# A change to a kernel

A Trainium2 kernel in raw Bass. Each change is traced through the code before it is run; then its result is given, and at the end why.

## The inputs

From the reference program:

~~~python
D_MODEL = 1024
BATCH = 1
SEQ = 256
DEPTH = 1
MEM_LEN = 256
HEAD_DIM = 64
LRU_WIDTH = D_MODEL // 2
LRU_BLOCKS = 8
LRU_BLOCK_W = LRU_WIDTH // LRU_BLOCKS
CONV_W = 4
LRU_C = 8.0
MOBA_HEADS = 4
MOBA_WIDTH = MOBA_HEADS * HEAD_DIM
MOBA_BLOCK = 256
MOBA_TOPK = 3
Q_CHUNK = 128
MEM_HEADS = 4
MEM_WIDTH = MEM_HEADS * HEAD_DIM
MIX_WIDTH = LRU_WIDTH + MOBA_WIDTH + MEM_WIDTH
IN_WIDTH = 2 * LRU_WIDTH + 3 * MOBA_WIDTH + MEM_WIDTH
D_FF = ((8 * D_MODEL // 3 + 127) // 128) * 128
NORM_EPS = 1e-6
DEPTH_2 = 2
CHUNK = 64
Q_BLOCK = 128
EPS = 1e-6
MAX_OFFSET = 4096
HG_HEADS = 4
HG_DK = 128
HG_DV = 128
HG_WIDTH = HG_HEADS * HG_DV
MLA_HEADS = 8
MLA_NOPE = 64
MLA_ROPE = 32
MLA_V = 64
MLA_Q_LORA = 384
MLA_KV_LORA = 256
MLA_DQK = MLA_NOPE + MLA_ROPE
MLA_WIDTH = MLA_HEADS * MLA_V
ROPE_BASE = 10000.0
N_EXPERTS = 16
N_GROUPS = 4
EXPERTS_PER_GROUP = N_EXPERTS // N_GROUPS
TOPK_GROUPS = 1
TOP_K = 2
D_EXPERT = 512
IN_COLS = int(sum(IN_SIZES))
_drawn_inputs = setup_inputs
def setup_inputs(seed=0):
    out = dict(first_inputs(seed))
    for name, value in second_inputs(seed + 1).items():
        if name != "x":
            out[name + "_2"] = value
    return out
def setup_inputs(seed=0):
    import zlib
    import numpy as np
    out = dict(_drawn_inputs(seed))
    spreads = {}
    factors = {'ffn1_norm': 3.167,
     'mix_norm': 4.784,
     'mem_norm': 8.0,
     'lru_a_b': 27.211,
     'lru_x_b': 21.348,
     'moba_q_norm': 6.528,
     'moba_k_norm': 4.124,
     'mem_q_norm': 5.165,
     'mem_k_norm': 8.0,
     'ffn2_norm': 3.191,
     'norm1_g_2': 4.068,
     'hg_lb_logits_2': 4.631,
     'hg_norm_g_2': 29.069,
     'q_norm_g_2': 21.704,
     'kv_norm_g_2': 19.268,
     'final_g_2': 8.724,
     'lru_conv_b': 3.359,
     'norm2_g_2': 8.0,
     'router_bias_2': 8.0}
    for name, (base, spread) in spreads.items():
        noise = np.random.default_rng([zlib.crc32(name.encode()), seed]).standard_normal(out[name].shape)
        drawn = base * np.exp(spread * noise) if base else spread * noise
        out[name] = __import__('jax').numpy.asarray(drawn.astype(out[name].dtype))
    for name, factor in factors.items():
        out[name] = (out[name] * factor).astype(out[name].dtype)
    return out
~~~

## The kernel

This version passes the check below. Parts that the changes do not touch are left out, as marked.

~~~python
from contextlib import ExitStack
import numpy as np
import concourse.bass as bass
from concourse import mybir
F32 = mybir.dt.float32
F32R = mybir.dt.float32r
I32 = mybir.dt.int32
U8 = mybir.dt.uint8
ALU = mybir.AluOpType
ACT = mybir.ActivationFunctionType
AX = mybir.AxisListType
P = 128
# ... lines 13 to 55 left out
def build(nc, a):
    ctx = ExitStack()
    with ctx:
# ... lines 59 to 62 left out
        bank = [ctx.enter_context(nc.psum_tensor(f"bank{i}", [P, 512], F32)) for i in range(8)]
# ... lines 64 to 74 left out
        ones = sb("ones", [P, P])
# ... lines 76 to 86 left out
        level_mask = sb("level_mask", [P, 8, P])
# ... lines 88 to 226 left out
        before = view(24096, P)
# ... lines 228 to 232 left out
        fin = level_mask[:, :, :].rearrange("p a b -> p (a b)")
# ... lines 234 to 491 left out
        def _(pool):
# ... lines 493 to 512 left out
            ins.then_inc(s["patterns"], 1)
# ... lines 514 to 545 left out
            pool.memset(level_mask[:, 0:7, :], 0.0)
# ... lines 547 to 549 left out
            for n, L in enumerate(LEVELS[:-1]):
                upper.append(level_mask[:, n, :].rearrange("p (m two c) -> p m two c", two=2, c=L)[:, :, 1, :])
# ... lines 552 to 560 left out
            link(pool.memset(level_mask[:, 7, :], 0.0))
            pool.affine_select(out=level_mask[:, 7, :], in_=level_mask[:, 7, :], compare_op=ALU.not_equal, fill=1.0,
                               base=0, pattern=[[-1, P]], channel_multiplier=1).then_inc(s["patterns"], 1)
# ... lines 564 to 578 left out
        def _(act):
# ... lines 580 to 599 left out
            def norm(between=None, behind=None):
                A(stat[:, 5, 31:32], ones[:, 0:1], ACT.Sqrt)
# ... lines 602 to 820 left out
            A(stat[:, 5, 31:32], ones[:, 0:1], ACT.Sqrt)
# ... lines 822 to 1052 left out
        def _(pe):
# ... lines 1054 to 1352 left out
                                             start=first and hl == 0, stop=last and hl == 1)
                        else:
                            for c in range(2):
                                ins = mm(acc[2 * t + c][:, :], put_narrow[c * HALF:(c + 1) * HALF, t * P:(t + 1) * P],
                                         ye_half[c * HALF:(c + 1) * HALF, :], start=first, stop=last)
                    ins.then_inc(s["scattered"], 1)
                def turn_hidden(e, i=0):
                    pe.wait_ge(s["m_prod"], TURN * i + (NE * l + e + 1))
                    for j in range(slots_of(e) // QUART):
                        ins = tr(bank[4][:, j * P:(j + 1) * P], hid[:, j * P:(j + 1) * P], ident[:, :])
                    ins.then_inc(s["m_hidT"], 1)
                def spread(b):
                    for n in range(4):
                        if b:
                            pe.wait_ge(s["pos_out"], 8 * l + n + 1)
                        for ee in range(2):
                            ins = mm(bank[n][:, ee * SEQ:(ee + 1) * SEQ], sel_r[0:NE, 8 * b + 2 * n + ee, :], posT[0:NE, :],
                                     start=True, stop=True)
                        ins.then_inc(s["pos_bc"], 1)
                def gate_up(e, i=0):
                    pe.wait_ge(s["w_slot"], TURN * i + (NE * l + e + 1))
                    rows("g0", e, bank[4], 0, i)
                    rows("g1", e, bank[4], 1, i)
                    rows("u1", e, bank[5], 1, i)
                def expert(e, i=0):
                    rows("u0", e, bank[5], 0, i)
                    weights(e, i)
                    down(e - 1, i)
                    gate_up(e, i)
                    scatter(e - 1, i)
                    turn_hidden(e, i)
                gather()
                pe.wait_ge(s["xg_act"], (KC // 2) * l + 1)
                weights(0)
                pe.wait_ge(s["xg_act"], (KC // 2) * (l + 1))
                order_rows(l, bank[6])
                pe.wait_ge(s["xg_dve"], (KC // 2) * l + 1)
                rows("u0", 0, bank[5], 0)
                gate_up(0)
                pe.wait_ge(s["routed"], 3 * l + 2)
                for t in range(T):
                    tr(bank[0][0:NE, t * P:(t + 1) * P], slot_no[:, t * NE:(t + 1) * NE], ident[:, :])
                    ins = tr(bank[0][0:NE, SEQ + t * P:SEQ + (t + 1) * P], rt[:, 15, t * NE:(t + 1) * NE], ident[:, :])
                ins.then_inc(s["pos_turned"], 1)
                pe.wait_ge(s["posT"], 4 * l + 3)
                for t in range(T):
                    ins = mm(bank[7][:, t * NE:(t + 1) * NE], combT_sparse[:, t * P:(t + 1) * P], turned_order[0:NE, :],
                             start=True, stop=True)
                ins.then_inc(s["pos_turned"], 1)
                spread(0)
                turn_hidden(0)
                spread(1)
                down(0)
                rows("u0", 1, bank[5], 0)
                pe.wait_ge(s["posT"], 4 * (l + 1))
                weights(1)
                gate_up(1)
                pe.wait_ge(s["pos_out"], 8 * l + 8)
                scatter(0, first=True)
                turn_hidden(1)
                with pe.Fori(0, (NE - 4) // TURN) as i:
                    for e in (2, 3, 4):
                        expert(e, i)
                expert(14)
                expert(15)
                down(NE - 1)
                scatter(NE - 1, last=True)
                pe.wait_ge(s["scattered"], NE * (l + 1))
                pe.sem_inc(s["acc_quarter"], 1)
            def ada_sums(l, out):
                pe.wait_ge(s["ada_sum"], ADA_OPS * (l + 1))
                for n, (row, half) in enumerate((4 * q + r, half) for q in range(3) for half in range(2) for r in range(4)):
                    g = 32 * (row % 4)
                    m = 2 * row + half
                    ins = mm(out[g:g + 32, half * FB:(half + 1) * FB], row_pick[:, 12 - row:44 - row], ada_cols(m),
                             start=n < 4, stop=n >= 16, skip_group_check=True)
                ins.then_inc(s["ada_turned"], 1)
            def ada_turn(l, out):
                pe.wait_ge(s["ada_rows"], l + 1)
                pe.wait_ge(s["small_in"], 1)
# ... lines 1433 to 1441 stand in the diff
                    ins = mm(out[half][:, :], ones[:, :], diag[:, 4 * half:4 * half + 4, :], start=True, stop=True)
                ins.then_inc(s["gate_bc"], 1)
            pe.wait_ge(s["ident"], 1)
            turn(range(2))
            pe.wait_ge(s["rows_in"], 16 * (N_ROW_DMA - N_ROW_HW))
            pe.wait_ge(s["rows_in_hw"], 16 * N_ROW_HW)
            for t in range(2):
                tr(bank[0][:, t * P:(t + 1) * P], prow[:, t, :], ident[:, :])
            for l in range(LAYERS):
                ins = tr(bank[1][:, l * 48:(l + 1) * 48], abrow[0:48, l, :], ident[0:48, 0:48])
            ins.then_inc(s["prowT"], 1)
            turn(range(2, KC))
            n1 = DFF // FB
            ffn("ffn1", n1, 0, 0)
            pe.wait_ge(s["product"], n1)
            turn_memory()
            pe.wait_ge(s["x"], 2)
            ada_sums(0, bank[0])
            mem_product("mem_kv0", bank[1])
            pe.wait_ge(s["x"], 4)
            mem_product("mem_kv1", bank[2])
            turn()
            by_feature("w_in0", bank[3], hT_lo, turned=1)
            by_feature("w_in1", bank[4], hT_lo)
            by_feature("w_in2", bank[5], hT_lo)
            by_feature("w_in3", bank[6], hT_lo)
            by_token("w_in4", bank[7], hT_lo)
            pe.wait_ge(s["qk_in"], 1)
            by_token("w_in5", bank[1], hT_lo)
            pe.wait_ge(s["v_out"], 1)
            by_token("w_in6", bank[2], hT_lo)
            pe.wait_ge(s["xl"], 1)
            by_token("w_in7", bank[3], hT_lo)
            pe.wait_ge(s["small_loads"], SMALL_IN)
            pe.wait_ge(s["mix_step_dve"], MIX_STEP["lru_xb"])
            pe.wait_ge(s["xl"], 2)
            pe.wait_ge(s["v_out"], 2)
            pe.wait_ge(s["qk_in"], 2)
            for g in range(2):
                for c in range(LC):
                    ins = mm(bank[2 + 2 * g + c // 2][:, (c % 2) * SEQ:(c % 2 + 1) * SEQ], lru_w_all[:, g, c, :],
                             xb[:, c, :], start=True, stop=True)
            ins.then_inc(s["lru_gates"], 1)
            pe.wait_ge(s["mix_step_dve"], MIX_STEP["qkn"])
            pe.wait_ge(s["lru_ri"], 1)
            rows_ = xn[:, :, :].rearrange("p t d -> p (t d)")
            for w in range(4):
                for pair in range(2):
                    for t in range(T):
                        ins = tr(QK_BANK[w][:, pair * SEQ + t * P:pair * SEQ + (t + 1) * P],
                                 rows_[:, w * 512 + t * 256 + pair * P:w * 512 + t * 256 + (pair + 1) * P], ident[:, :])
            ins.then_inc(s["qkT"], 1)
            pe.wait_ge(s["qk_act"], 1)
            pe.wait_ge(s["mix_step_dve"], MIX_STEP["qk_dve"])
            for att in range(2):
                for t in range(T):
                    keys = P if att == 0 and t == 0 else SEQ
                    for par in range(2):
                        if att and t and par:
                            pe.wait_ge(s["att_bank"], 1)
                        for pair in range(2):
                            ins = mm(S_BANK[att][2 * t + par][:, pair * keys:(pair + 1) * keys],
                                     qkT[par * HD:(par + 1) * HD, 2 * att, pair, t * P:(t + 1) * P],
                                     qkT[par * HD:(par + 1) * HD, 2 * att + 1, pair, 0:keys], start=True, stop=True)
                    ins.then_inc(s["att_s"], 1)
            pe.wait_ge(s["att_p"], 1)
            for c in range(12):
                h, (t, kb) = c // 3, ((0, 0), (1, 0), (1, 1))[c % 3]
                ins = tr(PT_BANK[0][c // 4][:, (c % 4) * P:(c % 4 + 1) * P], att_p[:, 2 * h + t, kb * P:(kb + 1) * P], ident[:, :])
            ins.then_inc(s["att_pT"], 1)
            pe.wait_ge(s["att_p"], 2)
            for h in range(4):
                for t in range(T):
                    for kb in range(T):
                        ins = tr(PT_BANK[1][h][:, kb * SEQ + t * P:kb * SEQ + (t + 1) * P],
                                 att_p[:, 8 + 2 * h + t, kb * P:(kb + 1) * P], ident[:, :])
            ins.then_inc(s["att_pT"], 1)
            pe.wait_ge(s["moba_pT_out"], 1)
            for h in range(4):
                o = (h % 2) * HD
                out = PT_BANK[0][0][o:o + HD, (h // 2) * SEQ:(h // 2 + 1) * SEQ]
                mm(out, v2[:, 0, 0, h * HD:(h + 1) * HD], moba_pT[:, 3 * h * P:(3 * h + 2) * P], start=True, stop=False)
                ins = mm(out[:, P:SEQ], v2[:, 0, 1, h * HD:(h + 1) * HD], moba_pT[:, (3 * h + 2) * P:(3 * h + 3) * P], start=False, stop=True)
            ins.then_inc(s["att_pv"], 1)
            pe.wait_ge(s["mix_step_dve"], MIX_STEP["mem_pT_out"])
            for h in range(4):
                for kb in range(T):
                    o = (h % 2) * HD
                    ins = mm(PT_BANK[1][0][o:o + HD, (h // 2) * SEQ:(h // 2 + 1) * SEQ],
                             v2[:, 1, kb, h * HD:(h + 1) * HD], mem_pT[:, h, kb, :], start=kb == 0, stop=kb == T - 1)
            ins.then_inc(s["att_pv"], 1)
            pe.wait_ge(s["mix_heads"], 1)
            for n in (2, 3, 0, 1):
                if n == 0:
# ... lines 1536 to 1546 stand in the diff
                if l == 0:
                    ada_sums(1, bank[3])
                by_feature(f"proj6.{l}", bank[2], hT_lo_l)
                if l == 0:
                    ada_turn(1, bank[7])
                by_feature(f"proj7.{l}", bank[3], hT_lo_l)
                by_feature(f"proj2.{l}", bank[4], hT_lo_l)
                by_feature(f"proj3.{l}", bank[5], hT_lo_l)
                by_token(f"proj4.{l}", bank[6], hT_lo_l)
                pe.wait_ge(s["mod"], 2)
                by_token(f"proj5.{l}", bank[7], hT_lo_l)
                pe.wait_ge(s["h_act"], 3 * l + 1)
                by_token(f"misc0.{l}", bank[0], hT_lo_l)
                by_token(f"misc1.{l}", bank[1], hT_lo_l)
                pe.wait_ge(s["h_act"], 3 * l + 2)
                by_token(f"misc2.{l}", bank[2], hT_lo_l)
                by_token(f"gates0.{l}", bank[3], hT_lo_l)
                pe.wait_ge(s["latents"], run)
                for k in range(5):
                    for t in range(T):
                        ins = tr(bank[k // 2][:, (k % 2) * SEQ + t * P:(k % 2) * SEQ + (t + 1) * P],
                                 misc[:, t, k * P:(k + 1) * P], ident[:, :])
                ins.then_inc(s["cT"], 1)
                pe.wait_ge(s["cT_out"], 2 * l + 1)
                pe.wait_ge(s["h_act"], 3 * l + 3)
                pe.wait_ge(s["h_dve"], 3 * l + 3)
                for n in range(2):
                    pos = place[f"q_up{n}.{l}"]
                    landed(pos)
                    w = slot_view(pos, 3 * QL)
                    for t in range(T):
                        for k in range(3):
                            ins = mm(bank[4 + 2 * n + t][:, 0:QL], cT[:, k, t * P:(t + 1) * P], w[:, k, :],
                                     start=k == 0, stop=k == 2)
                    ins.then_inc(tiles_used, 1)
                pe.wait_ge(s["gates"], 8 * l + 1)
                pos = place[f"kv_up.{l}"]
                rows_product(pos, cT[:, 3:5, :], bank[0:4], True, True)
                pe.wait_ge(s["cT_out"], 2 * run)
                pe.wait_ge(s["rope"], 2 * run)
                def mla_turn(half, src, event):
                    for h in range(4 * half, 4 * half + 4):
                        for t in range(T):
                            ins = tr(T_BANK[h % 4 // 2][0:DQK, (h % 2) * SEQ + t * P:(h % 2) * SEQ + (t + 1) * P],
                                     src[:, t, h, :], ident[:, :])
                    ins.then_inc(s[event], 1)
                def mla_scores(part):
                    for h in (range(MH), range(4), range(4, MH))[part]:
                        t, keys = (1, SEQ) if part else (0, P)
                        at = (h % 4 if part else h) * keys
                        ins = mm(T_BANK[at // 512][:, at % 512:at % 512 + keys], qT96[0:DQK, h, t * P:(t + 1) * P],
                                 kT96[h // 4][0:DQK, h % 4, 0:keys], start=True, stop=True)
                    ins.then_inc(s["mla_s"], 1)
                def second_pT(half, out):
                    for n in range(8):
                        ins = tr(out[n // 4][:, (n % 4) * P:(n % 4 + 1) * P],
                                 p_second[:, 4 * half + n // 2, (n % 2) * P:(n % 2 + 1) * P], ident[:, :])
                    ins.then_inc(s["mla_pT"], 1)
                def mla(n):
                    if n < 2:
                        if n:
                            pe.wait_ge(s["mla_qk"], 4 * l + 1)
                        mla_turn(n, q96, "mla_turned")
                    elif n < 4:
                        if n == 2:
                            pe.wait_ge(s["mla_qk"], 4 * l + 2)
                        else:
                            pe.wait_ge(s["mla_qk"], 4 * l + 3)
                        mla_turn(n - 2, k96, "mla_turned")
                    elif n < 7:
                        if n == 4:
                            pe.wait_ge(s["mla_qk"], 4 * l + 4)
                        else:
                            pe.wait_ge(s["mla_max"], 3 * l + n - 4)
                        mla_scores(n - 4)
                    else:
                        pe.wait_ge(s["mla_max"], 3 * l + 3)
                        pe.wait_ge(s["mla_p"], 3 * l + 1)
                        for h in range(MH):
                            ins = tr(T_BANK[h // 4][:, (h % 4) * P:(h % 4 + 1) * P], p_first[:, h, :], ident[:, :])
# ... lines 1627 to 1638 left out
                        pe.wait_ge(s["level_added"], 9 * l + n)
                        left = right = hy[:, :].rearrange("p (h s) -> p h s", h=HGH)
                    for t in range(T):
                        for h in range(HGH):
                            ins = mm(bank[4 + t][:, h * P:(h + 1) * P], left[:, h, t * P:(t + 1) * P],
                                     right[:, h, t * P:(t + 1) * P], start=True, stop=True)
                    ins.then_inc(s["level"], 1)
                    mla(n)
                pe.wait_ge(s["gates"], 8 * l + 7)
                pe.wait_ge(s["mla_p"], 3 * l + 2)
                second_pT(0, P_BANK)
                pe.wait_ge(s["hy"], 8 * l + 8)
                pe.wait_ge(s["level_added"], 9 * l + 8)
                y = hy[:, :].rearrange("p (h s) -> p h s", h=HGH)
                for h in range(HGH):
                    ins = mm(bank[4][:, h * P:(h + 1) * P], y[:, h, 0:P], y[:, h, P:SEQ], start=True, stop=True)
                ins.then_inc(s["level"], 1)
                pe.wait_ge(s["pT_act"], 2 * l + 1)
                pe.wait_ge(s["mla_p"], 3 * l + 3)
                second_pT(1, T_BANK)
                pe.wait_ge(s["level_added"], 9 * l + 9)
                vh_ = vh[:, :, :].rearrange("p t (h c) -> p t h c", h=HGH)
                for h in range(HGH):
                    mm(bank[4][:, h * P:(h + 1) * P], attT[:, 0, h, :], vh_[:, 0, h, :], start=True, stop=True)
                for h in range(HGH):
                    mm(bank[5][:, h * P:(h + 1) * P], attT[:, 1, h, :], vh_[:, 1, h, :], start=True, stop=False)
                    ins = mm(bank[5][:, h * P:(h + 1) * P], attT[:, 2, h, :], vh_[:, 0, h, :], start=False, stop=True)
                ins.then_inc(s["hg_o"], 1)
                pe.wait_ge(s["gates"], 8 * l + 8)
                pe.wait_ge(s["pT_act"], 2 * l + 2)
                pe.wait_ge(s["pT_dve"], run)
                for h in range(MH):
                    o, at = (h % 2) * MV, (h // 2 % 2) * SEQ
                    out = bank[h // 4][o:o + MV, at:at + SEQ]
                    mm(out[:, 0:P], vm[:, 0, h, :], pT_first[:, h, :], start=True, stop=True)
                    for kb in range(T):
                        ins = mm(out[:, P:SEQ], vm[:, kb, h, :], pT_second[:, h, kb, :], start=kb == 0, stop=kb == T - 1)
                ins.then_inc(s["mla_pv"], 1)
                pe.wait_ge(s["ymT_lo"], run)
                for n in range(2):
                    rows_parts(f"br_b{n}.{l}", [z[:, 2 * n:2 * n + 2, :] for z in ymT_parts], bank[4:8], n == 0, n == 1)
                    if n == 0:
                        pe.wait_ge(s["oa_rows"], run)
                        for h in range(HGH):
                            for t in range(T):
                                ins = tr(bank[2 + h // 2][:, (h % 2) * SEQ + t * P:(h % 2) * SEQ + (t + 1) * P],
                                         oa[:, t, h * P:(h + 1) * P], ident[:, :])
                        ins.then_inc(s["oaT"], 1)
                pe.wait_ge(s["oaT_lo"], run)
                for n in range(2):
                    rows_parts(f"br_a{n}.{l}", [z[:, 2 * n:2 * n + 2, :] for z in oaT_parts], acc, n == 0, n == 1,
                               "br_half" if n else None)
                for t in range(T):
                    pe.wait_ge(s["merged"], T * l + t + 1)
                    for k in range(KC):
                        ins = tr(bank[4 + k // 2][:, (k % 2) * SEQ + t * P:(k % 2) * SEQ + (t + 1) * P],
                                 merged[:, t, k * P:(k + 1) * P], ident[:, :])
                        if t and k % 2:
                            ins.then_inc(s["mergedT"], 1)
                for n in range(4):
                    pe.wait_ge(s["mT_dve"], 4 * l + n + 1)
                    rows_parts(f"w_out{n}.{l}", [z[:, 2 * n:2 * n + 2, :] for z in mT_parts], acc, n == 0, n == 3,
                               by_quarter=n == 3)
                    if n == 1:
                        pe.wait_ge(s["mT_dve"], 4 * l + 3)
                        for k in range(4):
                            for g in range(4):
                                mm(bank[6][32 * g:32 * g + 32, 4 * k:4 * k + 4], ident[:, k::4], modc[:, l, 24 + g:40:4],
                                   start=True, stop=True)
                        gate_rows(2 * l + 1, bank[4:6])
                pe.wait_ge(s["x"], 14 + 8 * l)
                gate_rows(2 * l + 2, bank[0:2])
                turn(by_row=True)
                have_hT(6 + 2 * l)
                pe.wait_ge(s["small_loads"], SMALL_IN)
                for k in range(KC):
                    g = 32 * (k % 4)
                    ins = mm(bank[3][g:g + 32, 0:SEQ], router[:, k, :], hT[:, k, :], start=k < 4, stop=k >= 4, skip_group_check=True)
                ins.then_inc(s["logit_groups"], 1)
                pe.wait_ge(s["logit_rows"], run)
# ... lines 1719 to 1725 stand in the diff
                pe.wait_ge(s["gbc"], 2 * l + 2)
                twice = member[:, 0:NE].unsqueeze(1).broadcast_to([P, 2, NE])
                mm(bank[1][:, NE:3 * NE].rearrange("p (a e) -> p a e", a=2), ones[:, :], twice, start=True, stop=False,
                   skip_group_check=True)
# ... lines 1730 to 1736 stand in the diff
                with pe.If(fits_):
                    sparse(l)
                with pe.Else():
                    order_rows(l, bank[3])
                    for t in range(T):
                        ins = tr(bank[2][0:NE, t * P:(t + 1) * P], rt[:, 15, t * NE:(t + 1) * NE], ident[:, :])
                    ins.then_inc(s[f"full_pe.{l}"], 1)
                    pe.wait_ge(s[f"full_dve.{l}"], 1)
                    for e in range(NE):
                        ins = mm(bank[e // 2][:, (e % 2) * SEQ:(e % 2 + 1) * SEQ], sel[0:NE, e, :], combT[:, :],
                                 start=True, stop=True)
                    ins.then_inc(s[f"full_pe.{l}"], 1)
                    pe.wait_ge(s[f"full_act.{l}"], 1)
                    pe.wait_ge(s[f"full_dve.{l}"], 2)
                    every_token(l)
                    pe.sem_inc(s["acc_quarter"], 4)
                    if l < LAYERS - 1:
                        for name, n in SLOT_COUNTS["pe"]:
                            pe.sem_inc(s[name], n)
        @block.vector
        def _(v):
            done = [0]
            def link(ins):
                done[0] += 1
                ins.then_inc(s["dve_chain"], 1)
                v.wait_ge(s["dve_chain"], done[0])
            ts, tt, stt, cp = v.tensor_scalar, v.tensor_tensor, v.scalar_tensor_tensor, v.tensor_copy
            M, AD = ALU.mult, ALU.add
            def used(name):
                v.wait_ge(tiles_used, place[name] + 1)
            roots = [0]
            def inverse_root(n, width, meanwhile=None):
                roots[0] += 1
                ts(stat[:, 1, 0:n], stat[:, 0, 0:n], 1.0 / width, EPS, M, AD).then_inc(s["ms"], 1)
                if meanwhile:
                    meanwhile()
                v.wait_ge(s["root"], roots[0])
                link(v.reciprocal(stat[:, 3, 0:n], stat[:, 2, 0:n]))
                link(tt(stat[:, 6, 0:n], stat[:, 3, 0:n], stat[:, 3, 0:n], M))
                link(tt(stat[:, 6, 0:n], stat[:, 6, 0:n], stat[:, 1, 0:n], M))
                link(ts(stat[:, 6, 0:n], stat[:, 6, 0:n], -0.5, 1.5, M, AD))
                link(tt(stat[:, 3, 0:n], stat[:, 3, 0:n], stat[:, 6, 0:n], M))
            squares = [0]
            invs = [0]
            by_row = lambda z: z.rearrange("p t (h q k) -> p (t h) q k", h=2, k=4)
            as_rows = lambda z: z.rearrange("p t (h k q) -> p (t h) q k", h=2, k=4)
            def mean_square(t):
                squares[0] += 1
                roots[0] += 1
                v.wait_ge(s["sq"], 2 * squares[0])
                stt(stat[:, 2, t:t + 1], stat[:, 0, t:t + 1], EPS, stat[:, 1, t:t + 1], AD, AD).then_inc(s["ms"], 1)
            def scale_of(t):
                ms, root, inv, fix = [stat[:, n, t:t + 1] for n in (2, 3, 4, 6)]
                v.wait_ge(s["root"], roots[0])
                link(v.reciprocal(inv, root))
                link(stt(fix, inv, inv, ms, M, M))
                link(ts(fix, fix, -0.5, 1.5, M, AD))
                invs[0] += 1
                tt(inv, inv, fix, M).then_inc(s["inv"], 1)
                v.wait_ge(s["inv"], invs[0])
                c = slice(0, 512)
                ts(xn[:, t, c], x[:, t, c], inv, None, M).then_inc(s["xn"], 1)
            def both_scales():
                scale_of(0)
                mean_square(1)
                scale_of(1)
            def normalise(src, dst):
                for t in range(T):
                    ins = v.tensor_tensor_reduce(dst[:, t, :], src[:, t, :], src[:, t, :], 1.0, 0.0, M, AD,
                                                 stat[:, 0, t:t + 1])
                link(ins)
                inverse_root(T, D)
                for t in range(T):
                    ins = ts(dst[:, t, :], src[:, t, :], stat[:, 3, t:t + 1], None, M)
                return ins
            def turn(run, dst, scale, bias):
                for k in range(KC - 2, KC):
                    if k % 2 == 0:
                        v.wait_ge(s["xnT"], 4 * (run - 1) + k // 2 + 1)
                    src = bank[4 + k // 2][:, (k % 2) * SEQ:(k % 2 + 1) * SEQ]
# ... lines 1817 to 2062 left out
            def rope_angles():
                v.wait_ge(s["patterns"], 2)
# ... lines 2065 to 2086 left out
            v.memset(ones[:, :], 1.0)
# ... lines 2088 to 2240 left out
            v.wait_ge(s["patterns"], 2)
            for l in range(LAYERS):
# ... lines 2243 to 2338 left out
                def add_level(n, mask):
                    v.wait_ge(s["level"], 9 * l + n + 1)
                    m = level_mask[:, mask, :].unsqueeze(1).broadcast_to([P, HGH, P])
                    here = level_mask[:, mask, :].bitcast(I32).unsqueeze(1).broadcast_to([P, HGH, P])
# ... lines 2343 to 2514 left out
                link(v.tensor_tensor_scan(off_f[:, 0, :], ones[:, 0:NE], count, 0.0, M, AD))
# ... lines 2516 to 2588 left out
~~~

## The check

Each version is built for the chip and then run in the instruction-level simulator with its race detector on. The run must end, and the outputs must be finite and agree with the reference within bounds. A version can fail by a data race, a semaphore race, a deadlock, NaN or inf, wrong values, a read of memory that it has not written, or a refusal by the build. The simulator fills memory that was never written with NaN and refuses most reads of bytes that still belong to an earlier tile.

## Change 1, to the kernel above

~~~diff
--- before.py
+++ after.py
@@ -1433,9 +1433,9 @@
                 for q in range(4):
                     ins = mm(out[:, 12 * q:12 * q + 12], ada_rows[:, q * P:(q + 1) * P], group_sum[:, 0:12], start=True, stop=True)
                 ins.then_inc(s["ada_turned"], 1)
-            def keep_clock(n):
+            def keep_clock(n, moving=level_mask[:, 0:4, :]):
                 for _ in range(n):
-                    mm(bank[7][:, :], ones[:, :], x[:, 0, 0:512], start=True, stop=True)
+                    mm(bank[7][:, :], ones[:, :], moving, start=True, stop=True)
             def gate_rows(run, out):
                 pe.wait_ge(s["diag"], run)
                 for half in range(2):
@@ -1536,11 +1536,13 @@
                     pe.wait_ge(s["mix_step_dve"], MIX_STEP["mix_lru"])
                 rows_product(place[f"w_out{n}"], mixT[:, 2 * n:2 * n + 2, :], MIX_ACC, n == 2, n == 1, by_quarter=n == 1)
             ada_turn(0, bank[0])
+            keep_clock(1)
             turn()
             pe.wait_ge(s["mod"], 1)
             ffn("ffn2", n1, n1, 2)
             for l in range(LAYERS):
                 run = l + 1
+                keep_clock(5 if l else 2)
                 turn()
                 by_feature(f"proj0.{l}", bank[0], hT_lo_l, turned=3 + l)
                 by_feature(f"proj1.{l}", bank[1], hT_lo_l)
@@ -1719,7 +1721,7 @@
                 for t in range(T):
                     ins = mm(bank[2][:, t * NE:(t + 1) * NE], small_a[:, 0, t * P:(t + 1) * P], group_sum[:, :], start=True, stop=True)
                 ins.then_inc(s["logits"], 1)
-                keep_clock(3)
+                keep_clock(3, x[:, 0, 0:512])
                 pe.wait_ge(s["member"], run)
                 pe.wait_ge(s["slot_patterns"], run)
                 member = rt[:, 14, :]
@@ -1730,7 +1732,7 @@
                 mm(bank[1][:, 0:2 * NE], before, member, start=False, stop=False, skip_group_check=True)
                 mm(bank[1][:, 2 * NE:3 * NE], ones[:, :], member[:, NE:2 * NE], start=False, stop=True, skip_group_check=True)\
                     .then_inc(s["counts"], 1)
-                keep_clock(4)
+                keep_clock(4, x[:, 0, 0:512])
                 pe.wait_ge(s["fits"], run)
                 pe.wait_ge(s["combine"], run)
                 fits_ = pe.value_load(fits[0:1, 0:1], min_val=0, max_val=1)
~~~

### Trace

1. The hunks in order.
   - Hunk 1: `keep_clock` gains `moving=level_mask[:, 0:4, :]` in place of the fixed `x[:, 0, 0:512]`. It writes `bank[7]` and reads `ones`.
   - Hunk 2: `keep_clock(1)` after `ada_turn(0, bank[0])`, and `keep_clock(5 if l else 2)` at the head of each layer before `turn()`. Both read `level_mask` and write bank 7.
   - Hunks 3 and 4: the old calls pass `x[:, 0, 0:512]` explicitly, so their operands are unchanged.

2. Shape and legality. `level_mask` is `[P, 8, P]`, so `[:, 0:4, :]` is 4 x 128 = 512 moving columns, and `bank[7][:, :]` is `[P, 512]` F32, which is 2 KiB, one bank. The output is 2-D against a 3-D moving operand; `mm(out[half][:, :], ones[:, :], diag[:, 4 * half:4 * half + 4, :], ...)` has that same form. The default argument is evaluated when `def keep_clock` runs, and `level_mask` is allocated near the top. Legal.

3. Who writes `level_mask[:, 0:4, :]` before the first read? The pool writes `pool.memset(level_mask[:, 0:7, :], 0.0)` and then fills through `upper`. The last pool write visible is the `affine_select` on slot 7 with `.then_inc(s["patterns"], 1)`. The vector engine waits `s["patterns"]` for 2 before its uses. Does the PE have an order after it? The first PE read is after the whole first half: `pe.wait_ge(s["mix_heads"], 1)` and the `ada_turn` waits. The PE waits on vector results such as `mix_step_dve`; `rope_angles` begins with `v.wait_ge(s["patterns"], 2)`, but its call sites are left out. The other printed wait, `v.wait_ge(s["patterns"], 2)`, stands immediately before `for l in range(LAYERS):` in the vector program.

4. Does that vector wait precede something the PE has waited on at `keep_clock(1)`? At that point the PE has passed `ada_rows` >= 1 inside `ada_turn(0)`. The matching increments are left out. For the layer-head call, `ffn("ffn2")` has consumed products, still before the vector layer loop. So the order for the first read depends on where `rope_angles()` is called or on pool increments unseen. The pool's mask work is in its opening section, while the PE is by then past an ffn and a mixer, so the values are physically present; only the formal order is open on the printed lines.

5. Is `level_mask` rewritten? `fin = level_mask[:, :, :].rearrange("p a b -> p (a b)")` is an alias over all 8 x 128 = 1024 columns, exactly one D_MODEL row. The name suggests a final-norm gain loaded or broadcast at the end, after the last `add_level`. The last `level_mask` read by the new code is `keep_clock(5)` at l = 1, before `turn()` of that layer. Vector's own mask reads for l = 1 come later in the layer, since `add_level` waits on `s["level"]` values that the PE raises after that keep_clock. A write of `fin` must follow those vector reads, which follow the PE's in-order level matmuls, which follow the keep_clock matmuls. Matmuls complete in program order, so that overwrite is ordered behind the new reads.

6. Bank 7 at `keep_clock(1)`. Who last read it? `by_token("w_in7")` and the mixer use banks 1 to 7: w_in4 wrote bank 7, then S_BANK, PT_BANK and MIX_ACC whose numbers are left out. The PE has waited for `att_p` 2, `mix_heads` and the transposed evacuations, so earlier tenants were drained. If MIX_ACC includes bank 7, the residual add of `w_out` by the vector engine might still be reading. Which wait closes that? `rows_product(..., MIX_ACC, ..., by_quarter=n == 1)` issues last products, then `ada_turn(0, bank[0])` writes bank 0, and `turn()` afterwards writes banks 4 to 7, with its wait on xn. MIX_ACC is not printed.

7. Bank 7 at layer heads. `turn` ends in bank 7 for k = 6, 7. ffn2's turn was evacuated from bank 7 before its matmuls write there. The ffn output accumulates in `acc`; with `gate_rows(2 * l + 2, bank[0:2])` and `br_b` in `bank[4:8]`, `acc` appears to be banks 0 to 3: `br_a` writes `acc` while `merged` goes to banks 4 to 7. But the sparse path has `order_rows(l, bank[6])` and `mm(bank[7][:, t * NE:...])`, and `gate_up` uses 4 and 5, with scatter into `acc[2 * t + c]`, four banks, and `spread` filling banks 0 to 3. So there `acc` cannot be banks 0 to 3 once `pos_out` drains unless spread finishes first: `scatter(0, first=True)` follows `pos_out` 8, which fits.

8. Layer 1: `keep_clock(5)` after `sparse(0)`, whose end waits `scattered`. Bank 7 was last written by the `combT_sparse` matmul; its reader feeds `posT` to 4, awaited in `pe.wait_ge(s["posT"], 4 * (l + 1))`. In the Else branch `bank[e // 2]` reaches bank 7 for e = 14, 15, and the `full_act`/`full_dve` waits follow. The following `every_token` is unseen.

9. Values. bank 7 results are discarded: each next tenant starts with `start=True` or a transpose. 0/1 masks times ones stay finite. Does `turn()` overwrite bank 7 safely? Same engine, in order.

10. Weighing. The riskiest new access is the keep_clock read of `level_mask` at its first call, then bank 7 beside unseen evacuations. No printed line shows a failing order; the `ada_rows` and `posT` waits and in-order matmuls close what can be closed. The forecast is a pass, with a race as the main alternative.

Verdict before the run: it passes the check (chance of passing: 66 in 100).

### Result

The version failed with a data race.

~~~text
RaceCondition: Single-core race (core 0)
READ(sb_level_mask) without proper synchronization with prior op WRITE(sb_level_mask) which is Pool instruction #60, but this READ is only synchronized with Pool instructions through #38.
Prior Instruction I-1157 :  PL Memset out=[dt.float32@sb_level_mask_set:[[1024, 128], [1, 896]]] mode=Const constant=0 
Current Instruction I-4298 :  PE Matmult out=[dt.float32@bank7_set:[[512, 128], [1, 512]]] in=[dt.float32@sb_level_mask_set:[[1024, 128], [1, 512]], dt.float32@sb_ones_set:[[128, 128], [1, 128]]] start_tensor_calc=True stop_tensor_calc=True tile_size=(128, 128) tile_position=(0, 0) 
~~~

## Trying a fix

The message sets a read of `level_mask` by the tensor engine, I-4298 into `bank7`, against I-1157, the pool's memset of 896 columns, which is `pool.memset(level_mask[:, 0:7, :], 0.0)`. That write is Pool instruction #60, while the read is ordered only behind Pool instructions through #38. The default `moving=level_mask[:, 0:4, :]` set this off: the calls that change 2's hunk adds have no wait for the masks, and steps 3 and 4 left that order open. A repair can put the read behind the pool's last mask write, the `affine_select` that increments `patterns`. The vector engine waits for `patterns` at 2 before it uses the masks. The same wait before `keep_clock(1)` also covers the calls at the layer heads, which come later in the same program.

~~~diff
--- before.py
+++ after.py
@@ -1537,4 +1537,5 @@
                 rows_product(place[f"w_out{n}"], mixT[:, 2 * n:2 * n + 2, :], MIX_ACC, n == 2, n == 1, by_quarter=n == 1)
             ada_turn(0, bank[0])
+            pe.wait_ge(s["patterns"], 2)
             keep_clock(1)
             turn()
~~~

The count 2 is the one on which the vector engine already relies, so the wait should cover every mask write, and one wait covers all later calls. A deadlock would need the pool's mask section to depend on a later tensor event, which is unlikely. The larger risk is a second race that this one hid: a reader of bank 7 in left-out lines at `keep_clock(1)` or at a layer head. A pass is more likely than not. Chance of passing: 77 in 100.

The patched version passed the check.

The pass confirms the edge and shows no second fault at bank 7 or in the layer-head calls; the patched version was not run on a chip. The wait cures the race and keeps every added call, giving up only TensorE's freedom to run ahead of the mask fill. "change 2's hunk" is wrong: the calls come from hunk 2 of change 1. That the `affine_select` is "the pool's last mask write" rests partly on left-out lines.

## Why change 1 failed

The rule is that an engine's read of a buffer that another engine fills needs a wait, its own or one passed through another engine, that reaches the write. It is the message's, and the Trainium skill's architecture overview agrees: engines run in parallel and are ordered only through semaphores. Before the change `keep_clock` read `x[:, 0, 0:512]`, and the mask reader shown was vector code with its own wait. A chip has no such order either. Harm to results there is doubtful, not run: the products go to `bank[7]` as warm-up, and by then the memset has probably finished.

On a chip. The fault is also one of the chip's own rules: nothing there keeps that order either, and harm to the results is doubtful.

The trace in hindsight. Step 3 found the right pair and asked the right question. Step 4 then left it open: "the values are physically present; only the formal order is open on the printed lines". Elapsed time was set against an order not yet found, though the check includes a race detector. Step 10 turned the open point into "No printed line shows a failing order" and forecast a pass. It also counted the `ada_rows` wait among those that "close what can be closed", though step 4 had found no printed increment behind it and the message shows that no wait passed by then reached the memset.

The print pointed the other way. No printed line of the TensorE program waits on `s["patterns"]`, while the vector engine does so immediately before its layer loop.

Step 4 also let the unseen call site of `rope_angles()` keep a pass alive instead of counting it as risk. Step 7 infers which banks `acc` occupies from neighbouring uses and settles nothing. Step 8 states as fact that the `combT_sparse` matmul is the last writer of bank 7, though `down` runs after it and its body, with the banks it writes, is left out. The patched version passed with bank 7 as the change left it, so the doubts of steps 6 to 8 hid no fault that the check found.

To carry over. When an edit makes an engine read a buffer that another engine fills, find a wait on the reader's queue, or a chain through engines it waited on, that reaches an increment made once the fill is complete; the distance between the two in the program orders nothing.
